# A change to a kernel

A Trainium2 kernel in raw Bass. Each change is traced through the code before it is run; then its result is given, and at the end why.

## The inputs

From the reference program:

~~~python
D_MODEL = 1024
BATCH = 1
SEQ = 256
DEPTH = 2
HEAD_DIM = 64
GROUP_W = D_MODEL // 4
MIX_W = 4 * GROUP_W
DIFF_HEADS = GROUP_W // HEAD_DIM
DIFF_QK_DIM = HEAD_DIM // 2
CONV_W = GROUP_W
CONV_KERNEL = 31
GMLP_HEADS = GROUP_W // HEAD_DIM
GMLP_W = GROUP_W
CHUNK = 128
FOX_HEADS = GROUP_W // HEAD_DIM
FOX_W = GROUP_W
D_FF = ((8 * D_MODEL // 3 + 127) // 128) * 128
Q_BLOCK = 128
N_MOD = 9
EPS = 1e-6
NEG_INF = -1e30
DIFF_Q0 = 0
DIFF_K0 = DIFF_Q0 + DIFF_HEADS * 2 * DIFF_QK_DIM
DIFF_V0 = DIFF_K0 + DIFF_HEADS * 2 * DIFF_QK_DIM
CONV0 = DIFF_V0 + DIFF_HEADS * HEAD_DIM
GMLP0 = CONV0 + 2 * CONV_W
FOX_Q0 = GMLP0 + 2 * GMLP_W
FOX_K0 = FOX_Q0 + FOX_W
FOX_V0 = FOX_K0 + FOX_W
FOX_F0 = FOX_V0 + FOX_W
IN_COLS = FOX_F0 + FOX_HEADS
DIL_GROUPS = ((128, 1), (512, 4), (2048, 16))
HEADS_PER_DIL_GROUP = 4
N_HEADS_A = HEADS_PER_DIL_GROUP * len(DIL_GROUPS)
N_HEADS_B = 6
N_HEADS_C = 6
N_HEADS = N_HEADS_A + N_HEADS_B + N_HEADS_C
MIX_WIDTH = N_HEADS * HEAD_DIM
def setup_inputs(seed=0):
    out = dict(first_inputs(seed))
    for name, value in second_inputs(seed + 1).items():
        if name != "x":
            out[name + "_2"] = value
    return out
def setup_inputs(seed=0):
    import zlib
    import numpy as np
    out = dict(_drawn_inputs(seed))
    spreads = {}
    factors = {'diff_qk_g': 7.763,
     'diff_out_g': 5.028,
     'conv_b': 7.022,
     'conv_norm_g': 5.49,
     'conv_norm_b': 8.0,
     'gmlp_norm_g': 8.0,
     'gmlp_norm_b': 8.0,
     'gmlp_bs': 3.074,
     'fox_qk_g': 8.0}
    for name, (base, spread) in spreads.items():
        noise = np.random.default_rng([zlib.crc32(name.encode()), seed]).standard_normal(out[name].shape)
        drawn = base * np.exp(spread * noise) if base else spread * noise
        out[name] = jnp.asarray(drawn.astype(out[name].dtype))
    for name, factor in factors.items():
        out[name] = (out[name] * factor).astype(out[name].dtype)
    return out
~~~

## The kernel

This version passes the check below. Parts that the changes do not touch are left out, as marked.

~~~python
from contextlib import ExitStack
import math
import numpy as np
import concourse.bass as bass
from concourse import mybir
F32 = mybir.dt.float32
F32R = mybir.dt.float32r
ALU = mybir.AluOpType
ACT = mybir.ActivationFunctionType
AX = mybir.AxisListType
P = 128
D = 1024
S = 256
L = 2
KT = D // P
# ... lines 16 to 40 left out
    at, parts = {}, []
    def put(name, a):
        at[name] = sum(p.shape[1] for p in parts)
# ... lines 44 to 58 left out
        for half in (0, 8):
# ... lines 60 to 72 left out
    before = (k < q).astype(np.float32)
    before = np.concatenate([before[:P, :], before[P:, P:]], axis=1)
# ... lines 75 to 94 left out
        self.part, self.layer, self.count = "pre", None, {}
    def layers(self, block):
        for layer in range(L):
# ... lines 98 to 100 left out
        self.layer = None
# ... lines 102 to 108 left out
    def step(self, mark=None, sem=None, by=1):
        s = sem or self.own
        self.count[s.name] = self.count.get(s.name, 0) + by
        if mark:
            self.plan.marks[self.part, mark] = (s.name, self.part, self.count[s.name])
        return by
# ... lines 115 to 120 left out
    def at(self, mark=None):
        if mark is None:
            return self._value(self.own.name, self.part, self.count.get(self.own.name, 0))
        if not self.old.marks:
            return 1
        for part in PARTS[PARTS.index(self.part)::-1]:
            if (part, mark) in self.old.marks:
                return self._value(*self.old.marks[part, mark])
        raise KeyError(mark)
    def _chunks(self, phase, n, one, two):
        layer = self.layer or 0
# ... lines 132 to 134 left out
    def freed(self, phase, i, before=False):
# ... lines 136 to 152 left out
FF_PARTS = ((0, 6), (6, 6), (12, 5), (17, 5))
DN_PARTS = ((0, 8), (8, 8), (16, 8), (24, 8))
# ... lines 155 to 174 left out
        layer, c = layer - 1, c + ADA_CHUNKS
# ... lines 176 to 181 left out
Z_UNITS = (("ca", (0, 1), 768, False), ("cg", (2, 3), 1024, False), ("dq", (4,), 0, False), ("dk", (5,), 256, False),
# ... lines 183 to 193 left out
AFTER_F2, AFTER_DN = ("f1", "z2 0"), ("z2 1", "final")
# ... lines 195 to 198 left out
def k_tiles(phase, i):
    if phase in ("f1out", "f2out"):
        return FF_PARTS[i % 4]
    if phase == "dn":
        return DN_PARTS[i % 4]
    if phase[0] == "z" and i < 4:
        return 4 * (i % 2), 4
    return 0, 8
# ... lines 207 to 209 left out
def out_bank(g, c):
    return 2 - 2 * (g % 2) + c
class Head:
    def __init__(self, name, kind, maps, out_tile, half):
        self.name, self.kind, self.maps, self.out_tile, self.half = name, kind, maps, out_tile, half
# ... lines 215 to 228 left out
def place_heads(heads):
    n = {"two banks": 0, "four banks": 0, "stick banks": 0, "tp": 0, "pb": 0, "ps": 0}
    banks = {"two banks": (2, 3), "four banks": (2, 3, 0, 1), "stick banks": (2, 3, 4, 5), "pb": (4, 5)}
    last = {}
# ... lines 233 to 237 left out
        before = last.get((kind, i))
        last[kind, i] = frees
# ... lines 240 to 260 left out
def build(nc, dram, out, at, old):
    plan = Plan()
    with ExitStack() as ctx:
# ... lines 264 to 267 left out
        bank = ctx.enter_context(nc.psum_tensor("bank", [P, 8, 512], F32))
        ring = sb("ring", RING, 8, 256)
        w_hi, w_lo = sb("w_hi", 2, 8, 256, dtype=F32R), sb("w_lo", 2, 8, 256, dtype=F32R)
# ... lines 271 to 278 left out
        der = sb("der", 64)
# ... lines 280 to 344 left out
        vector_done, pool_done = sem("vector_done"), sem("pool_done")
# ... lines 346 to 368 left out
        def _(sp):
# ... lines 370 to 375 left out
            def ada_fill(layer, c):
                n = ada_sums(layer, c)
                if (layer, c) == (0, ADA_FIRST + 1):
                    sp.wait_ge(tensor_done, eng.at("first ada 1"))
# ... lines 380 to 447 left out
            def ffn(s, w_in, w_out, layer):
                for p in range(PAIRS):
                    if s == "f1" and layer == 0 and p > 0:
                        next(params, None)
                    for r in range(2):
# ... lines 453 to 455 left out
                        if s == "f1" and layer == 0 and (p, r) == (1, 1):
                            sp.wait_ge(tensor_done, eng.at("first ada row 3"))
# ... lines 458 to 461 left out
                for i in range(16):
# ... lines 463 to 465 left out
                    k0, nk = FF_PARTS[i % 4]
                    fill(s + "out", i, nk, chunk(w_out, layer, k0, nk, 256 * (i // 4)))
            for layer in eng.layers("one"):
                ffn("f1", dram["ffn1_w_in"], dram["ffn1_w_out"], layer)
                for _, chunks, col, _ in Z_UNITS:
                    for j, i in enumerate(chunks):
                        nk = 8 // len(chunks)
                        fill("z", i, nk, chunk(dram["w_in"], layer, nk * j, nk, col))
# ... lines 474 to 476 left out
            for layer in eng.layers("two"):
                for _, chunks, col, _ in Z2_UNITS:
                    for j, i in enumerate(chunks):
                        nk = 8 // len(chunks)
                        fill("z2", i, nk, chunk(dram["w_in_2"], layer, nk * j, nk, col))
# ... lines 482 to 488 left out
                for i in range(16):
                    k0, nk = DN_PARTS[i % 4]
                    fill("dn", i, nk, chunk(dram["w_down_2"], layer, k0, nk, 256 * (i // 4)))
# ... lines 492 to 498 left out
        def _(pool):
            eng = Engine(pool, pool_done, plan, old)
            def split(phase, i):
                r, q = slot_of(phase, i), split_slot(phase, i)
                for half, done in enumerate((weights_split, weights_free[r])):
                    k0, n = halves(phase, i)[half]
                    ks = slice(half * 4, half * 4 + n)
                    pool.wait_ge(weights_rounded, eng.split_chunk(phase, i) * 2 + half + 1)
                    pool.tensor_tensor(w_lo[:, q, ks], ring[:, r, k0:k0 + n], w_hi[:, q, ks], ALU.subtract) \
                        .then_inc(done, 1)
# ... lines 509 to 512 left out
            for layer in eng.layers("two"):
                for phase in ("z2", "up", "dn"):
# ... lines 515 to 518 left out
        def _(pe):
            eng = Engine(pe, tensor_done, plan, old)
            mm = pe.matmul
# ... lines 522 to 529 left out
            def terms(out, w, w_lo, x, x_lo, token_major, start, stop):
                for i, (a, b) in enumerate(((w, x), (w, x_lo), (w_lo, x))):
                    if token_major:
                        a, b = b, a
                    last = mm(out, a, b, start=start and i == 0, stop=stop and i == 2)
                return last
# ... lines 536 to 540 left out
            def product(phase, chunks, outs, token_major=False, free=(), first=None, part=(0, 1)):
                for by, mark in free:
# ... lines 543 to 546 left out
                for i in chunks:
                    q = split_slot(phase, i)
                    for half, (k0, n) in enumerate(halves(phase, i)):
# ... lines 550 to 552 left out
                        for k in range(n if first else 0):
                            kx, kw = k_tiles(phase, i)[0] + k0 + k, half * 4 + k
                            pe.wait_ge(scalar_done, eng.at(f"hi {first} {kx}"))
                            for c in range(2):
                                ws = cols(c)[0]
                                mm(outs[c], w_hi[:, q, kw, ws], hn[:, kx], start=kx == 0 and c == 0, stop=False)
                                mm(outs[c], w_lo[:, q, kw, ws], hn[:, kx], start=False, stop=False)
                            pe.wait_ge(vector_done, eng.at(f"split {first} {kx}"))
                            for c in range(2):
                                last = mm(outs[c], w_hi[:, q, kw, cols(c)[0]], hn_lo[:, kx],
                                          start=False, stop=kx == KT - 1 and c == 1)
                        for c, k in [] if first else [(c, k) for c in range(2) for k in range(n)]:
                            ws, xs = cols(c)
                            kx, kw = k_tiles(phase, i)[0] + k0 + k, half * 4 + k
                            last = terms(outs[c], w_hi[:, q, kw, ws], w_lo[:, q, kw, ws], hn[:, kx, xs],
# ... lines 568 to 574 stand in the diff
                    if last_x and i == chunks[-1]:
# ... lines 576 to 594 stand in the diff
                ks = ks or [k for k in range(KT) if k not in begun]
                ends = len(ks) + len(begun) == KT
                for c in range(2):
                    for by, mark in free[c:c + 1]:
                        pe.wait_ge(by, eng.at(mark))
                    if c == 0:
                        pe.wait_ge(weights_in[s], eng.arrived(phase, i))
                    for j, k in enumerate(ks):
                        if c == 0 and k in ready:
                            pe.wait_ge(vector_done, eng.at(ready[k]))
                        last = mm(outs[c], ring[:, s, k, c * P:(c + 1) * P], x[:, k, :],
                                  start=not begun and j == 0, stop=ends and j == len(ks) - 1)
                    if ends and c == 1:
                        last.then_inc(weights_free[s], 1)
                    elif ends:
                        last.then_inc(tensor_done, eng.step(done))
            def norm_sum(n):
                pe.wait_ge(vector_done, eng.at(f"added {n} 5"))
                mm(norm_total, ones, square_sum[:], start=True, stop=False)
                for k in (6, 7):
                    pe.wait_ge(scalar_done, eng.at(f"square {n} {k}"))
                    last = mm(norm_total, ones, square[:, k % 2], start=False, stop=(k == 7))
                last.then_inc(tensor_done, eng.step(f"sum {n}"))
            def ada_reduce(layer, c):
                n, col = ada_sums(layer, c), ada_column(c)
                pe.wait_ge(ada_summed, n + 1)
                for j in range(4):
                    js = slice(j * P, (j + 1) * P)
                    last = mm(bank[:, 7, col + j:col + j + 1], ada_acc[:, n % 2, js], ones[:, 0:1], start=True, stop=True)
                last.then_inc(ada_reduced, 1)
            def ada_fold(layer, batch):
# ... lines 626 to 632 left out
                for q in range(4):
                    last = mm(bank[:, 7, 4 * c:4 * (c + n)], tab("fold", P, 96 - 32 * q), sums[:, q],
# ... lines 635 to 644 left out
            for k in range(KT):
                last = mm(norm_total, ones, x_squares[:, k], start=(k == 0), stop=(k == KT - 1))
            last.then_inc(tensor_done, eng.step("sum f1"))
            def ada_product(c, parts):
                k = 0
                for i, nk in parts:
                    pe.wait_ge(first_ada_in[i], 16)
                    for j in range(nk):
                        last = mm(bank[0:1, 1, :], cond[:, k:k + 1], first_ada[i][:, j], start=(k == 0), stop=(k == KT - 1))
                        k += 1
                last.then_inc(tensor_done, eng.step(f"first ada row {c}"))
            def ada_turn(c):
                pe.wait_ge(scalar_done, eng.at(f"ada row {c}"))
                col = ada_column(c)
                for j in range(4):
                    last = mm(bank[:, 7, col + j:col + j + 1], ada_row[:, c // 2, j * P:(j + 1) * P], ones[0:1, 0:1],
                              start=True, stop=True)
                last.then_inc(tensor_done, eng.step(f"first ada {c}"))
# ... lines 663 to 668 left out
            for l in range(L):
                for j in range(4):
                    turn(bank[:, 6 * l, j * P:(j + 1) * P], rows_ws[:, l, j], f"ws turned {l}" if j == 3 else None)
            ada_turn(1)
            ada_reduce(0, 0)
            ada_product(3, ((3, 4), (4, 4)))
            ada_reduce(0, 2)
            ada_turn(3)
            def ffn(s, layer, following):
                for p in range(PAIRS):
                    for r in range(2):
                        b = bank[:, 2 * (p % 2) + r].rearrange("p (c s) -> p c s", c=2)
                        free = ((silu_done, f"{s} hi {p - 2}") if r else (parts_done, f"{s} gated {p - 2}"),)
                        product(s + "in", (2 * p + r,), (b[:, 0], b[:, 1]), first=s if p == r == 0 else None,
                                free=free if p >= 2 else ())
                    if (s, p) in (("f1", 9), ("f2", 8)):
# ... lines 685 to 691 stand in the diff
            def stick_scores(b, q, k):
                mm(b[:, 0:256], k[:, 0:P], q, start=True, stop=False, skip_group_check=True)
                mm(b[:, 256:384], k[:, P:S], q[:, P:S], start=False, stop=False, skip_group_check=True)
                for c0 in (0, 256):
                    last = mm(b[:, c0:c0 + P], ident_r[:], unseen[:], start=False, stop=c0 > 0, skip_group_check=True)
                return last
            def scores(hd, q, k, maps=(0, 1)):
                for m, (qi, ki, _, _) in enumerate(hd.maps):
                    if m not in maps:
                        continue
                    sbk, free = hd.sb[m]
                    if free:
                        pe.wait_ge(done_by(free), eng.at(free))
# ... lines 705 to 707 left out
                    else:
                        fox = hd.kind == "fox"
                        for c0, c1, n in ((0, P, P), (P, SCW, S)):
                            qq = slice(0, P) if c0 == 0 else slice(P, S)
                            last = mm(b[:, c0:c1], q[:, qi, qq], k[:, ki, 0:n], start=True, stop=not fox)
                            if fox:
                                last = mm(b[:, c0:c1], fa[:, qi, qq], fb[:, 0:n], start=False, stop=True)
                    last.then_inc(tensor_done, eng.step(f"scores {hd.name} {m}"))
            def turned(hd, q, k, tile):
                if hd.kind == "stick":
                    b, sp_ = bank[:, hd.sb[0][0]], tile[:, hd.tp[1][0], :]
                    pe.wait_ge(vector_done, eng.at(f"sp {hd.name}"))
                    mm(b[:, 0:256], tab("neg_suffix"), sp_[:, 0:256], start=False, stop=False, skip_group_check=True)
                    mm(b[:, 128:256], tab("neg_ones"), sp_[:, 256:384], start=False, stop=False, skip_group_check=True)
                    mm(b[:, 256:384], tab("neg_suffix"), sp_[:, 256:384], start=False, stop=True, skip_group_check=True) \
# ... lines 723 to 725 left out
                for m in range(len(hd.pb)):
                    pb, free = hd.pb[m]
                    if free:
                        pe.wait_ge(scalar_done, eng.at(free))
# ... lines 730 to 732 left out
            def outputs(hd, v, tt, evacuated):
# ... lines 734 to 737 left out
                for m in range(n):
                    pe.wait_ge(scalar_done, eng.at(f"copied {hd.name} {m}"))
                    vt = hd.maps[m][2]
                    p_ = tt[:, hd.ps[m][0]]
                    mm(b[:, 0:S], v[:, 0, vt * P:(vt + 1) * P], p_[:, 0:S], start=(m == 0), stop=False)
                    last = mm(b[:, P:S], v[:, 1, vt * P:(vt + 1) * P], p_[:, S:SCW], start=False, stop=(m == n - 1))
                last.then_inc(tensor_done, eng.step(f"out {hd.name}"))
            def attention(heads, q_of, tile, tt, filler):
                for i in range(len(heads) + STEPS_AFTER):
# ... lines 747 to 755 left out
                    for j, hd in enumerate(heads):
                        if j + lag(heads, j) + 1 == i:
                            outputs(hd, q_of(hd)[2], tt,
                                    f"heads {heads[0].name} {hd.pair - 2}" if hd.pair >= 2 else None)
            for layer in eng.layers("one"):
# ... lines 761 to 771 left out
                def z_unit(i):
                    name, chunks, _, tm = Z_UNITS[i]
                    b = bank[:, i % 4].rearrange("p (c s) -> p c s", c=2)
                    product("z", chunks, (b[:, 0], b[:, 1]), token_major=tm,
                            first="z" if i == 0 else None,
                            free=(z_free[name],) if name in z_free else ())
                def group_sum(name, group, b):
                    pe.wait_ge(scalar_done, eng.at(f"{name} squares"))
                    mm(bank[:, b], tab(group), qs[:, 0 if name in ("dq", "fq", "od") else 1, :],
# ... lines 781 to 794 left out
                for k in range(KT):
                    last = terms(bank[:, 4, 0:S], wf_hi[:, k], wf_lo[:, k], hn[:, k], hn_lo[:, k], False,
# ... lines 797 to 802 left out
                for j in range(4):
                    for c in range(2):
                        last = mm(bank[:, j // 2].rearrange("p (a c s) -> p a c s", a=2, c=2)[:, j % 2, c],
# ... lines 806 to 811 left out
                def between(i, rest):
# ... lines 813 to 816 left out
                    if i == 5:
                        pe.wait_ge(vector_done, eng.at("max d3 1"))
                        for j in range(2):
                            last = mm(bank[:, 0, 0:S], ones, cv[:, j, :], start=(j == 0), stop=(j == 1))
                        last.then_inc(tensor_done, eng.step("conv mean"))
                    if i == 6:
                        pe.wait_ge(scalar_done, eng.at("conv squares"))
                        for j in range(2):
                            last = mm(bank[:, 1, 0:S], ones, cg[:, j, :], start=(j == 0), stop=(j == 1))
# ... lines 826 to 829 left out
                    if i == 10:
                        pe.wait_ge(scalar_done, eng.at("od rstd"))
                        pe.wait_ge(scalar_done, eng.at("conv done"))
# ... lines 833 to 835 left out
                for i in range(4):
                    plain_product("o", i, mix, (bank[:, 2 * (i % 2), 0:S], bank[:, 2 * (i % 2) + 1, 0:S]), f"o {i}",
                                  begun=() if i else MIX_EARLY,
                                  ready={} if i else {0: "od normed", 6: "heads d0 2", 7: "heads d0 3"},
                                  free=((vector_done, f"h f2 {2 * i - 4}"), (vector_done, f"h f2 {2 * i - 3}"))
# ... lines 841 to 843 left out
            for layer in eng.layers("two"):
# ... lines 845 to 848 left out
                def z2_unit(p, part=(0, 1)):
                    _, chunks, _, tm = Z2_UNITS[p]
                    b = (bank[:, p % 4] if p < BEFORE_HEADS else bank[:, p % 2]).rearrange("p (c s) -> p c s", c=2)
                    before = p - (4 if p <= BEFORE_HEADS else 2)
                    product("z2", chunks, (b[:, 0], b[:, 1]), token_major=tm, part=part,
                            free=(freed_by(before),) if before >= 0 and 0 in part else (),
                            first=f"z2 {layer}" if p == 0 else None)
# ... lines 856 to 870 left out
                for i in range(4):
# ... lines 872 to 877 left out
                    for br, (_, k0, nk) in enumerate(y_parts):
# ... lines 879 to 881 left out
                        for c in range(2):
                            for k in range(nk):
                                last = mm(b[:, c], ring[:, s, k0 + k, c * P:(c + 1) * P], o2[:, k0 + k, :],
# ... lines 885 to 887 left out
                    last.then_inc(weights_free[s], 1)
                for i in range(4):
                    plain_product("wo", i, merged, (bank[:, 2 * (i % 2), 0:S], bank[:, 2 * (i % 2) + 1, 0:S]),
                                  f"wo {i}", ready={} if i else {0: "merged 2", 6: "merged 3"}, free=((vector_done, f"h up {2 * i - 4}"),
                                                   (vector_done, f"h up {2 * i - 3}")) if i >= 2 else ())
                for i in range(16):
                    b = bank[:, i % 4].rearrange("p (c s) -> p c s", c=2)
                    product("up", (i,), (b[:, 0], b[:, 1]), first=None if i else "up",
                            free=((parts_done, f"up split {i - 4}"),) if i >= 4
                            else () if i else ((vector_done, "h up 4"),))
                    if i == 0:
# ... lines 899 to 905 stand in the diff
            def token_sum(squares, stop):
                for t in range(2):
                    last = mm(bank[:, 4, t:t + 1], squares[:, t * P:(t + 1) * P], ones[:, 0:1],
                              start=squares is first_six and t == 0, stop=stop and t == 1, skip_group_check=True)
                return last
            first_six = square_sum
            pe.wait_ge(vector_done, eng.at("added final 5"))
            token_sum(first_six, False)
            for t in range(2):
                if t:
                    pe.wait_ge(vector_done, eng.at("h final 7"))
# ... lines 917 to 928 left out
        def _(act):
# ... lines 930 to 947 left out
            def round_half(phase, i, half):
                r, q = slot_of(phase, i), split_slot(phase, i)
                k0, n = halves(phase, i)[half]
                act.wait_ge(weights_used, eng.split_chunk(phase, i) * 2 + half + 1)
                f(w_hi[:, q, half * 4:half * 4 + n], ring[:, r, k0:k0 + n], ACT.Copy).then_inc(weights_rounded, 1)
# ... lines 953 to 1008 left out
            def ffn(s, following):
# ... lines 1010 to 1025 left out
                for i in range(2, 16):
                    round_chunk(s + "out", i)
                    if i in (5, 9, 13):
                        take_squares(following, (i // 2 - 2, i // 2 - 1))
# ... lines 1030 to 1086 left out
            def copy_row(c):
                act.wait_ge(tensor_done, eng.at(f"first ada row {c}"))
# ... lines 1089 to 1094 left out
            for layer in eng.layers("one"):
# ... lines 1096 to 1149 left out
                def between(i):
# ... lines 1151 to 1163 left out
                    if i == 8:
# ... lines 1165 to 1167 left out
                        for j in range(2):
                            f(mix[:, 2 + j, :], cd[:, j, :], ACT.Silu,
                              bias=par[:, R_CONV_NB + j:R_CONV_NB + j + 1],
                              scale=par[:, R_CONV_G + j:R_CONV_G + j + 1]) \
                                .then_inc(scalar_done, eng.step("conv done" if j else None))
# ... lines 1173 to 1181 left out
            for layer in eng.layers("two"):
                squares_and_norm(f"z2 {layer}", "z2")
                ahead[0] = 2
                def copy_out(p):
                    i, chunks, _, _ = Z2_UNITS[p]
                    act.wait_ge(weights_used, eng.at(f"used z2 {chunks[-1]}"))
# ... lines 1188 to 1263 left out
        def _(dve):
            eng = Engine(dve, vector_done, plan, old)
            tt, ts, stt = dve.tensor_tensor, dve.tensor_scalar, dve.scalar_tensor_tensor
            def col(t, i):
                return t[:, i:i + 1]
            def partial_sum(n, src, part, dst):
                nk = KT
                ts(part, src[:, 0], col(cond, 0), None, ALU.mult).then_inc(vector_done, eng.step())
                for k in range(1, nk - 1):
                    dve.wait_ge(vector_done, eng.at())
                    stt(part, src[:, k], col(cond, k), part, ALU.mult, ALU.add).then_inc(vector_done, eng.step())
                dve.wait_ge(vector_done, eng.at())
                stt(dst, src[:, nk - 1], col(cond, nk - 1), part, ALU.mult, ALU.add).then_inc(ada_summed, 1)
            def ada_sum(layer, c):
# ... lines 1278 to 1286 left out
                dve.tensor_reduce(ada_columns[:, 16 * place:16 * (place + 1)],
                                  turned_.rearrange("p (b r) -> p b r", r=32), AX.X, ALU.add) \
                    .then_inc(vector_done, eng.step(f"ada columns {place + ADA_FIRST}"))
            def modulation(layer, first, last, summed):
                if summed == (0, 3):
                    dve.wait_ge(ada_reduced, 2)
                    dve.wait_ge(tensor_done, eng.at("first ada 3"))
                else:
                    dve.wait_ge(ada_reduced, ada_batch(*summed)[1])
                at_ = MOD_TILES if first == 0 else first
                tt(mod[:, first:last], bank[:, 7, at_:at_ + last - first], par_all[:, layer, first:last], ALU.add) \
                    .then_inc(vector_done, eng.step())
                dve.wait_ge(vector_done, eng.at())
            def add_squares(n, g):
                for k in (2 * g, 2 * g + 1):
                    dve.wait_ge(vector_done, eng.at())
                    dve.wait_ge(scalar_done, eng.at(f"square {n} {k}"))
                    if k:
                        tt(norm_rstd if k < 5 else square_sum[:], square[:, k % 2], norm_rstd, ALU.add) \
# ... lines 1306 to 1316 left out
            for l in range(L):
                dve.wait_ge(tensor_done, eng.at(f"ws turned {l}"))
                tt(par_all[:, l, O_WST:O_WST + 512].rearrange("p (h t) -> p h t", h=4),
# ... lines 1320 to 1325 left out
            def scale_norm(n, gains, shift=None):
                dve.wait_ge(vector_done, eng.at())
                dve.wait_ge(scalar_done, eng.at(f"rstd {n}"))
                for k in range(KT + 1):
                    if k < KT:
                        if k >= 2:
                            dve.wait_ge(vector_done, eng.at())
                        stt(normed[:, k % 2], h[:, k, :], gains(k), norm_rstd,
                            ALU.mult, ALU.mult) \
                            .then_inc(vector_done, eng.step(f"normed k {n} {k}"))
                    if k:
                        dve.wait_ge(scalar_done, eng.at(f"hi {n} {k - 1}"))
                        if shift is None:
                            i = tt(hn_lo[:, k - 1, :], normed[:, (k - 1) % 2], hn[:, k - 1, :], ALU.subtract)
                        else:
                            i = stt(hn_lo[:, k - 1, :], normed[:, (k - 1) % 2], col(mod, shift + k - 1),
                                    hn[:, k - 1, :], ALU.add, ALU.subtract)
                        i.then_inc(vector_done, eng.step(f"split {n} {k - 1}"))
            def gated_scale(dst, scale_at, gain_at):
                return stt(der[:, dst:dst + 8], mod[:, scale_at:scale_at + 8], 1.0,
                           par[:, gain_at:gain_at + 8], ALU.add, ALU.mult)
            def ffn(s, gate_at, layer, following):
                for p in range(PAIRS):
# ... lines 1349 to 1356 left out
                    tt(bank[:, 2 * j], act_tmp[:, j], bank[:, 2 * j + 1], ALU.mult) \
                        .then_inc(vector_done, eng.step(f"{s} mult {p}"))
                    dve.wait_ge(silu_done, eng.at(f"{s} hi {p}"))
                    tt(gated[:, 2 * p:2 * p + 2, 1, :], bank[:, 2 * j].rearrange("p (c s) -> p c s", c=2),
                       gated[:, 2 * p:2 * p + 2, 0, :], ALU.subtract).then_inc(parts_done, eng.step(f"{s} gated {p}", parts_done))
                if s == "f1":
                    modulation(layer, 16, 48, (layer, 11))
                ts(der[:, 24:32], mod[:, gate_at:gate_at + 8], 0.5, None, ALU.mult) \
                    .then_inc(vector_done, eng.step())
                dve.wait_ge(vector_done, eng.at())
                for g in range(4):
                    of = ada_chunk(s + "out", g, layer)
                    if of:
                        ada_sum(*of)
                    if g:
# ... lines 1372 to 1377 stand in the diff
                            dve.wait_ge(weights_used, eng.at(f"used {s}out {4 * g + 3}"))
                        stt(h[:, k], bank[:, out_bank(g, c), 0:S], col(der, 24 + k), h[:, k], ALU.mult, ALU.add) \
                            .then_inc(vector_done, eng.step(f"h {following} {k}"))
            def maxima(hd, tile, maps=(0, 1, 2)):
                st = stat[:, hd.u % 4]
                if hd.kind == "stick":
                    t, sp_ = tile[:, hd.tp[0][0]], tile[:, hd.tp[1][0]]
                    if hd.tp[1][1]:
                        dve.wait_ge(tensor_done, eng.at(hd.tp[1][1]))
                    dve.wait_ge(scalar_done, eng.at(f"ln {hd.name}"))
                    stt(sp_, bank[:, hd.sb[0][0], 0:SCW], 0.0, t, ALU.max, ALU.add) \
                        .then_inc(vector_done, eng.step(f"sp {hd.name}"))
                    return
                for m, (_, _, _, mask) in enumerate(hd.maps):
                    if m not in maps:
                        continue
                    dve.wait_ge(tensor_done, eng.at(f"scores {hd.name} {m}"))
                    dve.sem_inc(passed[1], 1)
                    for j, (c0, c1) in enumerate(((0, P), (P, SCW))):
                        dve.tensor_tensor_reduce(
                            out=tile[:, hd.tp[m][0], c0:c1], in0=bank[:, hd.sb[m][0], c0:c1],
                            in1=tab(mask, c1 - c0, c0), scale=1.0, scalar=-3e38, op0=ALU.add, op1=ALU.max,
# ... lines 1400 to 1406 left out
                elif len(hd.maps) == 1:
# ... lines 1408 to 1412 left out
            def scaling(hd, tile):
# ... lines 1414 to 1418 left out
                if n == 3:
                    dve.tensor_reduce(st[:, 8:10], st[:, 10:16].rearrange("p (m j) -> p j m", j=2),
                                      AX.X, ALU.add).then_inc(vector_done, eng.step())
# ... lines 1422 to 1425 left out
                if hd.kind == "diff":
                    ts(st[:, 12:14], st[:, 12:14], small[:, 4:5], None, ALU.mult).then_inc(vector_done, eng.step())
                    dve.wait_ge(vector_done, eng.at())
                    for j, (c0, c1) in enumerate(((0, P), (P, SCW))):
# ... lines 1430 to 1432 left out
                        stt(a, b, st[:, 12 + j:13 + j], a, ALU.mult, ALU.add) \
# ... lines 1434 to 1450 left out
            def conv_taps(n):
                for j in range(tap[0], min(tap[0] + n, CONV_K)):
                    if j:
                        dve.wait_ge(vector_done, eng.at())
                    for i in range(2):
                        w = col(par, O_CW + 2 * j + i)
                        src = yp[:, i, j:j + S]
                        part = bank[:, 7, i * S:(i + 1) * S]
                        if j == 0:
                            ins = ts(part, src, w, col(par, R_CONV_B + i), ALU.mult, ALU.add)
                        else:
                            ins = stt(cv[:, i, :] if j == CONV_K - 1 else part, src, w, part, ALU.mult, ALU.add)
# ... lines 1463 to 1478 left out
            for layer in eng.layers("one"):
# ... lines 1480 to 1484 left out
                scale_norm("f1", lambda k: col(der, k), 0)
# ... lines 1486 to 1491 left out
                ts(der[:, 32:36], tab("in32", 4), col(par, R_DQ), None, ALU.mult).then_inc(vector_done, eng.step())
                ts(der[:, 36:38], tab("in64_eighth", 2), col(par, R_FQ), None, ALU.mult) \
                    .then_inc(vector_done, eng.step())
                ts(der[:, 38:39], col(par, R_DO), lam_init[:, 1:2], None, ALU.mult).then_inc(vector_done, eng.step())
                tt(small[:, 40:44], tab("in32", 4), par[:, O_FB:O_FB + 4], ALU.mult) \
                    .then_inc(vector_done, eng.step())
                dve.wait_ge(vector_done, eng.at())
                dve.tensor_reduce(small[:, 8:9], small[:, 40:44], AX.X, ALU.add).then_inc(vector_done, eng.step())
                lam = par[:, O_LAM:O_LAM + 128].rearrange("p (a b c) -> p a b c", a=2, b=2)
                tt(ft[:, 2, 0:64].rearrange("p (a c) -> p a c", a=2), lam[:, :, 0], lam[:, :, 1], ALU.mult) \
                    .then_inc(vector_done, eng.step())
                dve.wait_ge(vector_done, eng.at())
                dve.tensor_reduce(small[:, 0:2], ft[:, 2, 0:64].rearrange("p (a c) -> p a c", a=2), AX.X, ALU.add) \
                    .then_inc(vector_done, eng.step("lambda sums"))
                scale_norm("z", lambda k: col(der, 8 + k), 24)
# ... lines 1507 to 1511 left out
                tt(wf_parts[:, 1], forget, wf_parts[:, 0], ALU.subtract).then_inc(vector_done, eng.step())
# ... lines 1513 to 1542 left out
                tt(small[:, 4:5], small[:, 3:4], small[:, 2:3], ALU.subtract).then_inc(vector_done, eng.step())
                dve.wait_ge(vector_done, eng.at())
                tt(small[:, 4:5], small[:, 4:5], lam_init[:, 0:1], ALU.subtract).then_inc(vector_done, eng.step())
# ... lines 1546 to 1550 left out
                tt(ft[:, 1, :], ft[:, 1, :], ft[:, 0, :], ALU.subtract).then_inc(vector_done, eng.step())
                dve.wait_ge(vector_done, eng.at())
                dve.tensor_tensor_scan(ft[:, 2, :], ones[:, 0:1].to_broadcast([P, S]), ft[:, 1, :], 0.0,
                                         ALU.mult, ALU.add).then_inc(vector_done, eng.step())
# ... lines 1555 to 1579 left out
                for j in range(4):
# ... lines 1581 to 1585 left out
                    tt(dst, b, bias.to_broadcast([64, 2, P]), ALU.add).then_inc(vector_done, eng.step())
                    dve.wait_ge(vector_done, eng.at())
                    tt(dst, dst, u_[r, j // 2, :].rearrange("p (c t) -> p c t", c=2), ALU.mult) \
                        .then_inc(vector_done, eng.step("mixed out" if j == 3 else None))
                def between(i):
                    if i == 5:
                        dve.wait_ge(tensor_done, eng.at("conv mean"))
                        for j in range(2):
                            stt(cd[:, j, :], bank[:, 0, 0:S], -1.0 / 256, cv[:, j, :], ALU.mult, ALU.add) \
                                .then_inc(vector_done, eng.step("conv centred" if j else None))
                    if i == 7:
                        dve.wait_ge(scalar_done, eng.at("conv rstd"))
                        for j in range(2):
                            tt(cd[:, j, :], cd[:, j, :], rstd[:], ALU.mult) \
                                .then_inc(vector_done, eng.step("conv normed" if j else None))
                    if i == 9:
                        dve.wait_ge(scalar_done, eng.at("od rstd"))
                        for j in range(2):
                            stt(mix[:, j, :], od[:, j, :], col(der, 38), rr[:, 0, j * S:(j + 1) * S],
# ... lines 1605 to 1608 left out
                for i in range(4):
                    if i:
                        add_squares("f2", i - 1)
                    for c in range(2):
# ... lines 1613 to 1617 left out
                        stt(h[:, k, :], bank[:, 2 * (i % 2) + c, 0:S], col(mod, 40 + k), h[:, k, :],
                            ALU.mult, ALU.add).then_inc(vector_done, eng.step(f"h f2 {k}"))
                dve.wait_ge(vector_done, eng.at())
                scale_norm("f2", lambda k: col(der, 16 + k), 48)
                ffn("f2", 64, layer, AFTER_F2[layer])
            for layer in eng.layers("two"):
# ... lines 1624 to 1627 left out
                scale_norm(f"z2 {layer}", lambda k: col(norm2, 8 * layer + k))
                cosb = tab("cos", S).rearrange("p (o s) -> p o s", o=1).to_broadcast([P, 2, S])
                sinb = tab("sin", S).rearrange("p (o s) -> p o s", o=1).to_broadcast([P, 2, S])
                for n, i in enumerate(ROTARY):
# ... lines 1632 to 1638 left out
                    tt(by_cos[:, 0:t], src[:, 0:t], cosb[:, 0:t], ALU.mult) \
                        .then_inc(vector_done, eng.step(None if half else f"by cos {i}"))
                    dve.wait_ge(vector_done, eng.at())
                    tt(rot[:, 0:t], rot[:, 0:t], sinb[:, 0:t], ALU.mult).then_inc(vector_done, eng.step())
                    dve.wait_ge(vector_done, eng.at())
                    if i < 6:
                        dst = q2[:, 4 * i:4 * i + 4, :].rearrange("p (t a) s -> p t a s", a=2)
                        tt(rot[:, 0:t], rot[:, 0:t], by_cos[:, 0:t], ALU.add).then_inc(vector_done, eng.step())
# ... lines 1647 to 1653 left out
                    else:
                        k0 = 2 * (i - 6)
                        if half:
                            dve.tensor_copy(k2[:, k0 + 1, :], src[:, 1]).then_inc(vector_done, eng.step(f"by cos {i}"))
                        tt(k2[:, k0:k0 + t, :], rot[:, 0:t], by_cos[:, 0:t], ALU.add) \
# ... lines 1659 to 1661 left out
                for i in range(4):
# ... lines 1663 to 1666 left out
                    for br in range(3):
# ... lines 1668 to 1671 left out
                        tt(t if br else dst, b, g, ALU.mult).then_inc(vector_done, eng.step())
                        dve.wait_ge(vector_done, eng.at())
                        if br:
                            tt(dst, dst, t, ALU.add) \
                                .then_inc(vector_done, eng.step(f"merged {i}" if br == 2 else None))
                            dve.wait_ge(vector_done, eng.at())
                for i in range(4):
                    if i:
                        add_squares("up", i - 1)
                    for c in range(2):
# ... lines 1682 to 1686 left out
                        tt(h[:, k, :], bank[:, 2 * (i % 2) + c, 0:S], h[:, k, :], ALU.add) \
                            .then_inc(vector_done, eng.step(f"h up {k}"))
                    for k in (2 * i, 2 * i + 1):
                        dve.wait_ge(scalar_done, eng.at(f"hi up {k}"))
                        tt(hn_lo[:, k, :], normed[:, k % 2], hn[:, k, :], ALU.subtract) \
                            .then_inc(vector_done, eng.step(f"split up {k}"))
                rstd_2 = rstd.rearrange("p (o s) -> p o s", o=1).to_broadcast([P, 2, S])
                for i in range(16):
# ... lines 1695 to 1697 left out
                    both = bank[:, i % 4].rearrange("p (c s) -> p c s", c=2)
                    tt(both, both, rstd_2, ALU.mult).then_inc(vector_done, eng.step())
                    dve.wait_ge(vector_done, eng.at())
                    tt(bank[:, i % 4], act_tmp[:, i % 2], bank[:, i % 4], ALU.mult) \
                        .then_inc(vector_done, eng.step(f"up squared {i}"))
                    dve.wait_ge(relu_done, eng.at(f"up hi {i}"))
                    two = slice(2 * i, 2 * i + 2)
                    tt(up2[:, two, 1, :], bank[:, i % 4].rearrange("p (c s) -> p c s", c=2), up2[:, two, 0, :],
                       ALU.subtract).then_inc(parts_done, eng.step(f"up split {i}", parts_done))
                for g in range(4):
                    if g:
# ... lines 1709 to 1714 stand in the diff
                            dve.wait_ge(weights_used, eng.at(f"used dn {4 * g + 3}"))
                        tt(h[:, k], bank[:, 2 * (g % 2) + c, 0:S], h[:, k], ALU.add) \
                            .then_inc(vector_done, eng.step(f"h {AFTER_DN[layer]} {k}"))
                        if layer + 1 == L:
                            dve.wait_ge(vector_done, eng.at())
                            ts(result[:, k], h[:, k], col(norm2, 32 + k), None, ALU.mult) \
                                .then_inc(vector_done, eng.step(f"weighted {k}"))
            eng._close()
    return plan
def kernel(**inputs):
    import concourse.bacc as bacc
    from concourse.bass_utils import run_bass_kernel_spmd
    table, at = constant_tables()
    arrays = {name: np.ascontiguousarray(inputs[name]) for name in IN_NAMES}
    arrays["constants"] = table
    def program(old):
        nc = bacc.Bacc("TRN2", target_bir_lowering=False, num_devices=1)
# ... lines 1732 to 1739 left out
~~~

## The check

Each version is built for the chip and then run in the instruction-level simulator with its race detector on. The run must end, and the outputs must be finite and agree with the reference within bounds. A version can fail by a data race, a semaphore race, a deadlock, NaN or inf, wrong values, a read of memory that it has not written, or a refusal by the build. The simulator fills memory that was never written with NaN and refuses most reads of bytes that still belong to an earlier tile. The race detector takes semaphore waits and drains, with what follows from them, as order. Queue order serves between TensorE's matmuls and transposes, except in the row-tile case below; on another engine it does not order a compute instruction's write after an earlier compute instruction's read, whatever the distance. It also counts as data races, when nothing orders them, two engines on one PSUM bank and 32-partition quadrant, reads included; two matmuls from different row tiles of one tiling mode into one bank and quadrant; and two Pool instructions in which different Q7 cores both read or both write the same 16 partitions, the cores being counted from each operand's start partition. A wait on an engine's compute instruction covers its earlier compute instructions. Most reads of SBUF or PSUM bytes last written under another tensor's name are refused, padding included.

## Change 1, to the kernel above

~~~diff
--- before.py
+++ after.py
@@ -568,7 +568,7 @@
                                          hn_lo[:, kx, xs], token_major, kx == 0 and c == 0, kx == KT - 1 and c == 1)
                         last.then_inc(weights_used, eng.step(f"used {phase} {i}" if half else
                                                              f"half used {phase} {i}", weights_used))
-            def out_product(phase, chunks, x, outs, done, free, last_x):
+            def out_product(phase, chunks, x, banks, done, free, last_x):
                 total = sum(k_tiles(phase, i)[1] for i in chunks)
                 for i in chunks:
                     q = split_slot(phase, i)
@@ -576,19 +576,30 @@
                         pe.wait_ge(parts_done, eng.at(last_x))
                     for half, (k0, n) in enumerate(halves(phase, i)):
                         half_ready(phase, i, half)
+                        ends = half and i == chunks[-1]
                         for c in range(2):
                             if i == chunks[0] and half == 0:
                                 for by, mark in free[c:c + 1]:
                                     pe.wait_ge(by, eng.at(mark))
                             ws = slice(c * P, (c + 1) * P)
-                            for k in range(n):
-                                kx, kw = k_tiles(phase, i)[0] + k0 + k, half * 4 + k
-                                last = terms(outs[c], w_hi[:, q, kw, ws], w_lo[:, q, kw, ws], x[:, kx, 0], x[:, kx, 1],
-                                             False, kx == 0, kx == total - 1)
+                            both, first = bank[:, banks[c]], bank[:, banks[c], 0:S]
+                            kx, kw = k_tiles(phase, i)[0] + k0, half * 4
+                            order = [(k, low) for k in range(n) for low in range(2)]
+                            if ends:
+                                order.sort(key=lambda o: o[1])
+                            for k, low in order:
+                                if low:
+                                    last = mm(first, w_lo[:, q, kw + k, ws], x[:, kx + k, 0], start=False,
+                                              stop=kx + k == total - 1, skip_group_check=True)
+                                else:
+                                    last = mm(both, w_hi[:, q, kw + k, ws], x[:, kx + k].rearrange("p a s -> p (a s)"),
+                                              start=kx + k == 0, stop=False, skip_group_check=True)
+                                if ends and (k, low) == (n - 1, 0):
+                                    last.then_inc(tensor_done, eng.step(f"{done} low {c}"))
                             if c == 1:
                                 last.then_inc(weights_used, eng.step(f"used {phase} {i}" if half else
                                                                      f"half used {phase} {i}", weights_used))
-                            elif half and i == chunks[-1]:
+                            elif ends:
                                 last.then_inc(tensor_done, eng.step(done))
             def plain_product(phase, i, x, outs, done, ks=(), free=(), ready={}, begun=()):
                 s = slot_of(phase, i)
@@ -685,7 +696,7 @@
                         ada_fold(layer, 0 if s == "f1" else 2)
                 for g in range(4):
                     out_product(s + "out", tuple(range(4 * g, 4 * g + 4)), gated,
-                                (bank[:, out_bank(g, 0), 0:S], bank[:, out_bank(g, 1), 0:S]), f"{s} out {g}",
+                                (out_bank(g, 0), out_bank(g, 1)), f"{s} out {g}",
                                 ((vector_done, f"h {following} {2 * g - 4}"), (vector_done, f"h {following} {2 * g - 3}"))
                                 if g >= 2 else ((parts_done, f"{s} gated {PAIRS - 2}"),) if g == 0 else (),
                                 f"{s} gated {PAIRS - 1}" if g == 0 else None)
@@ -899,7 +910,7 @@
                         norm_sum("up")
                 for g in range(4):
                     out_product("dn", tuple(range(4 * g, 4 * g + 4)), up2,
-                                (bank[:, 2 * (g % 2), 0:S], bank[:, 2 * (g % 2) + 1, 0:S]), f"dn out {g}",
+                                (2 * (g % 2), 2 * (g % 2) + 1), f"dn out {g}",
                                 ((vector_done, f"h {AFTER_DN[layer]} {2 * g - 4}"), (vector_done, f"h {AFTER_DN[layer]} {2 * g - 3}"))
                                 if g >= 2 else ((parts_done, "up split 13"),) if g == 0 else (),
                                 "up split 15" if g == 0 else None)
@@ -1372,6 +1383,10 @@
                         add_squares(following, g - 1)
                     for c in range(2):
                         k = 2 * g + c
+                        dve.wait_ge(tensor_done, eng.at(f"{s} out {g} low {c}"))
+                        stt(h[:, k], bank[:, out_bank(g, c), S:2 * S], col(der, 24 + k), h[:, k], ALU.mult, ALU.add) \
+                            .then_inc(vector_done, eng.step())
+                        dve.wait_ge(vector_done, eng.at())
                         if c == 0:
                             dve.wait_ge(tensor_done, eng.at(f"{s} out {g}"))
                         else:
@@ -1709,6 +1724,10 @@
                         add_squares(AFTER_DN[layer], g - 1)
                     for c in range(2):
                         k = 2 * g + c
+                        dve.wait_ge(tensor_done, eng.at(f"dn out {g} low {c}"))
+                        tt(h[:, k], bank[:, 2 * (g % 2) + c, S:2 * S], h[:, k], ALU.add) \
+                            .then_inc(vector_done, eng.step())
+                        dve.wait_ge(vector_done, eng.at())
                         if c == 0:
                             dve.wait_ge(tensor_done, eng.at(f"dn out {g}"))
                         else:
~~~

### Trace

1. The hunks in order.
 - Hunk 1: the signature of `out_product` takes `banks` (bank numbers) in place of `outs` (two 256-column access patterns).
 - Hunk 2: in the loop, each k now has one matmul of `w_hi` against both halves of `x` (512 columns, a whole bank) and one of `w_lo` against `x[:, kx + k, 0]` into columns 0:S. In the last half of the last chunk the `w_hi` ones are sorted first, and the last of them steps a new mark `{done} low {c}` on `tensor_done`.
 - Hunks 3 and 4: the callers pass `(out_bank(g, 0), out_bank(g, 1))` for the ffn, and `(2 * (g % 2), 2 * (g % 2) + 1)` for "dn".
 - Hunk 5: the Vector engine's ffn waits for `low {c}`, adds columns S:2S of the bank into `h[:, k]`, waits for itself, then goes on to the old wait.
 - Hunk 6: the same for "dn", with `tt`.

2. Operands of the wide matmul. `gated` and `up2` are written as `gated[:, 2 * p:2 * p + 2, 1, :]`, so they have dims partition, tile, part, S. `x[:, kx + k].rearrange("p a s -> p (a s)")` is hi then lo, 512 columns. `bank` is `[P, 8, 512]` F32, so `bank[:, banks[c]]` is 512 fp32, one 2 KiB bank. The Trainium skill's PSUM page sets the limit for one matmul at exactly that. The operand closes as legal.

3. Arithmetic. Columns 0:S collect w_hi·x_hi from the wide matmul and w_lo·x_hi from the narrow one; columns S:2S collect w_hi·x_lo. The sum of both halves is the former three terms. The Vector engine adds the S:2S half with the same `col(der, 24 + k)` gain and then 0:S with that gain, so the value matches. For "dn" both adds carry no gain, as the old one did.

4. Accumulation flags. In the first chunk, half 0, `ends` is 0, so the order is (0,0), (0,1), (1,0) and so on. (0,0) has `start=kx + k == 0` true and covers the whole bank, so every later matmul adds to it. The sort in the last half cannot displace a start, since kx is far from 0 there. Does a second start in the bank clear bits? Only one is issued per bank and g, so no.

5. Bank reuse. Columns S:2S are newly used. Does anything live there? For g=0 the ffn uses banks 2 and 3, with `free` on `gated {PAIRS - 2}`; the modulus puts p=9 in banks 2 and 3 (22 tiles make 11 pairs). For g=1 banks 0 and 1 held p=10, and `last_x` of g=0, `gated {PAIRS - 1}`, precedes them on the TensorE queue. For g=2 the wait is on `h {following} 0` and `1`, marks stepped by the second Vector add of each k, which follows the first add on the same engine after a self-wait. For "dn" g=0 takes banks 0 and 1: `up split 13` covers i=12 and i=13; g=1 takes 2 and 3, covered by `up split 15`. All close.

6. Semaphore counts. For one g, `tensor_done` is stepped at `low 0`, then `out g` (c=0), then `low 1`; c=1's last matmul steps `weights_used`. Program order and step order agree, and `(n - 1, 0)` and the final `(n - 1, 1)` are different instructions, so no instruction carries both increments. The Vector engine waits in that order: `low 0`, `out g`, `low 1`, `used ...`. No cycle: TensorE waits on the Vector engine only for h marks two groups back. No deadlock appears.

7. Vector neighbours. The new `stt` writes `h[:, k]`, then `dve.wait_ge(vector_done, eng.at())` precedes the old `stt`, which reads and writes the same columns. The read after write is ordered. The operands are one PSUM input and one SBUF input, so the rule of at most one PSUM tensor holds.

8. The bank while the new Vector add reads it. Take ffn, g=0, c=0, the last chunk i=3 (`FF_PARTS` (17, 5)), half 1 with n matmuls per kind. The sorted order is (0,0) … (n-1,0), then (0,1) … (n-1,1). The increment stands under `if ends and (k, low) == (n - 1, 0)`, so it fires when the last wide matmul completes. After it on the queue come n matmuls `mm(first, w_lo[:, q, kw + k, ws], ...)` with `first = bank[:, banks[c], 0:S]`, that is, bank 2, columns 0:256, all 128 partitions.

9. The Vector engine meanwhile passes `dve.wait_ge(tensor_done, eng.at(f"{s} out {g} low {c}"))` and reads `bank[:, out_bank(g, c), S:2 * S]`, bank 2, columns 256:512, all partitions. Does any wait order this read after the w_lo matmuls? The wait that covers them is `{s} out {g}`, and it stands after the read. Does any wait make the w_lo matmuls follow the read? TensorE has none between (n-1,0) and (n-1,1). The byte columns are disjoint, but the skill's PSUM page says a TensorE write and a VectorE access at the same bank and quadrant collide even at disjoint columns, and that such accesses must be guarded by bank and quadrant rather than by address. The check counts the same.

10. Could an earlier Vector wait close it? Before it stand `add_squares(following, g - 1)` and, for c=1, the c=0 waits up to `out g`; `out g` is stepped by c=0's final matmul, before c=1's matmuls in the queue. So at c=1 too only `low 1` precedes the read, and n w_lo matmuls on bank 3 are unordered with it. A middle case, g=2, c=0, gives the same picture with bank 2. `ada_sum` for g waits on things in lines left out, but for c=1 nothing stands between the c=0 add and the `low 1` read, and that printed path is enough.

11. "dn", g=0, c=0: the `low 0` mark comes before n w_lo matmuls on bank 0, while `tt(h[:, k], bank[:, 2 * (g % 2) + c, S:2 * S], ...)` reads bank 0. The same fault, later in the program.

12. Weighing. Shapes, flags, values, reuse and counts closed. The pair in step 9 has no ordering edge in either direction on any schedule, and it is met in the first ffn's output product, before "dn". The forecast is a PSUM bank conflict between TensorE's trailing w_lo matmuls and the Vector engine's early read of the other half of that bank.

Verdict before the run: it fails with a data race (chance of passing: 4 in 100).

### Result

The version failed with a data race.

~~~text
PsumBankConflict: PSUM bank conflict (core 0): DVE READ(bank) and the earlier PE WRITE(bank) both use PSUM bank 2, partitions 0-31, and nothing orders them: the earlier instruction is PE instruction #1214 and engine DVE is only synchronized with PE instructions through #1212.
Prior Instruction I-3754 :  PE Matmult out=[dt.float32@bank_set+1024:[[4096, 128], [1, 256]]] in=[dt.float32r@gated_52_set+10752:[[11264, 128], [1, 256]], dt.float32r@w_lo_set+3328:[[4096, 128], [1, 128]]] start_tensor_calc=False stop_tensor_calc=True tile_size=(128, 128) tile_position=(0, 0)  update:S[tensor_done]++1
Current Instruction I-20329 : DVE TensorScalarPtr wait:S[tensor_done]>=14 out=[dt.float32@h_set:[[2048, 128], [1, 256]]] in=[dt.float32@bank_set+1280:[[4096, 128], [1, 256]], dt.float32@der_set+24:[[64, 128], [1, 1]], dt.float32@h_set:[[2048, 128], [1, 256]]] op0=AluOpType.mult reverse0=False op1=AluOpType.add reverse1=False apply_transpose=False is_tensor_scalar_addr=False is_scalar_tensor_tensor=True is_tensor_tensor_scan=False negate_second_output=False  update:S[vector_done]++1
~~~

## Trying a fix

Step 9 found this. PE #1214 is the narrow matmul on w_lo offset 3328, writing bank 2 at 1024; the Vector read of 1280, with S[tensor_done]>=14, is synchronized only through wide matmul #1212. Both additions must follow the bank's last matmul; step 11's "dn" needs the same.

~~~diff
--- before.py
+++ after.py
@@ -595,6 +595,4 @@
                                     last = mm(both, w_hi[:, q, kw + k, ws], x[:, kx + k].rearrange("p a s -> p (a s)"),
                                               start=kx + k == 0, stop=False, skip_group_check=True)
-                                if ends and (k, low) == (n - 1, 0):
-                                    last.then_inc(tensor_done, eng.step(f"{done} low {c}"))
                             if c == 1:
                                 last.then_inc(weights_used, eng.step(f"used {phase} {i}" if half else
@@ -1384,12 +1382,11 @@
                     for c in range(2):
                         k = 2 * g + c
-                        dve.wait_ge(tensor_done, eng.at(f"{s} out {g} low {c}"))
-                        stt(h[:, k], bank[:, out_bank(g, c), S:2 * S], col(der, 24 + k), h[:, k], ALU.mult, ALU.add) \
-                            .then_inc(vector_done, eng.step())
-                        dve.wait_ge(vector_done, eng.at())
                         if c == 0:
                             dve.wait_ge(tensor_done, eng.at(f"{s} out {g}"))
                         else:
                             dve.wait_ge(weights_used, eng.at(f"used {s}out {4 * g + 3}"))
+                        stt(h[:, k], bank[:, out_bank(g, c), S:2 * S], col(der, 24 + k), h[:, k], ALU.mult, ALU.add) \
+                            .then_inc(vector_done, eng.step())
+                        dve.wait_ge(vector_done, eng.at())
                         stt(h[:, k], bank[:, out_bank(g, c), 0:S], col(der, 24 + k), h[:, k], ALU.mult, ALU.add) \
                             .then_inc(vector_done, eng.step(f"h {following} {k}"))
@@ -1725,12 +1722,11 @@
                     for c in range(2):
                         k = 2 * g + c
-                        dve.wait_ge(tensor_done, eng.at(f"dn out {g} low {c}"))
-                        tt(h[:, k], bank[:, 2 * (g % 2) + c, S:2 * S], h[:, k], ALU.add) \
-                            .then_inc(vector_done, eng.step())
-                        dve.wait_ge(vector_done, eng.at())
                         if c == 0:
                             dve.wait_ge(tensor_done, eng.at(f"dn out {g}"))
                         else:
                             dve.wait_ge(weights_used, eng.at(f"used dn {4 * g + 3}"))
+                        tt(h[:, k], bank[:, 2 * (g % 2) + c, S:2 * S], h[:, k], ALU.add) \
+                            .then_inc(vector_done, eng.step())
+                        dve.wait_ge(vector_done, eng.at())
                         tt(h[:, k], bank[:, 2 * (g % 2) + c, 0:S], h[:, k], ALU.add) \
                             .then_inc(vector_done, eng.step(f"h {AFTER_DN[layer]} {k}"))
~~~

Each Vector read now follows the last matmul into its bank, in the ffn and in "dn", while the wide matmuls and both additions stay. Dropping the unused low mark restores the former tensor_done steps. The h marks still follow both additions, so bank reuse stays guarded. The remaining risk is a fault in left-out lines that the first conflict hid, such as another user of a bank's upper half; it looks small. Chance of passing: 88 in 100.

The patched version passed the check.

The run confirms that the ffn and "dn" output products pass once each Vector read follows its bank's last matmul; the patched version was not run on a chip. The patch cures the fault and keeps the wide matmul. It gives up the early addition, which leaves `order.sort(key=lambda o: o[1])` without a purpose. "Both additions must follow" is too strong: narrow matmuls that wait for the early read would also be ordered.

## Why change 1 failed

The rule comes from the message, and the Trainium skill's PSUM page agrees: TensorE and VectorE must be ordered per bank and 32-partition quadrant, whatever the columns. Before the change, the Vector engine first read a bank after `out {g}` or `used ...`, whose increments sit on the bank's last matmul.

On a chip the same page reports `PSUM_COLLISION` and wrong reads even at disjoint columns, so harm follows whenever the two overlap in time (not run).

The trace in hindsight. Steps 8 and 9 decided it, and both hold.

Two side claims are false.
- Step 6, "TensorE waits on the Vector engine only for h marks two groups back": at g = 0 it also waits on `gated {PAIRS - 2}` and `gated {PAIRS - 1}`, on `parts_done`, which the Vector engine increments.
- Step 7, "one PSUM input and one SBUF input": the `stt` has three inputs, the third being `der`, an SBUF pointer scalar. The limit of one PSUM tensor still holds.

The result settles n as 2 there. Step 10's c = 1 case and step 11's "dn" read follow from the code but no run showed them failing; the patched version has neither. Step 10 left `ada_sum`'s waits open and is wrong to call the printed path enough, since those waits stand before the c = 1 read too; the message shows that they did not help at g = 0 of the ffn, and for later g the lines that would tell are left out.

To carry over. When a completion mark is placed before the end of a group of matmuls so that another engine can use finished columns, check whether any later matmul still writes that bank and quadrant without waiting for that access; disjoint columns do not make the access safe.
